# A change to a kernel

A Trainium2 kernel in Tile. Each change is traced through the code before it is run; then its result is given, and at the end why.

## The inputs

From the reference program:

~~~python
D_MODEL = 1024
BATCH = 1
SEQ = 512
DEPTH = 2
N_EVEN = (DEPTH + 1) // 2
N_ODD = DEPTH // 2
GRID_W = 64
CONV_DIM = 512
CONV_WIDTH = 31
SSM_DIM = 512
SSM_GROUP = 16
SSM_GROUPS = SSM_DIM // SSM_GROUP
SSM_STATE = 64
MIX_DIM = CONV_DIM + SSM_DIM
AB_IN_DIM = 2 * CONV_DIM + SSM_DIM
NA_HEADS = 16
NA_HEAD_DIM = D_MODEL // NA_HEADS
NA_WIN_ROWS = 8
NA_WIN_COLS = 16
FFN_DIM = -(-(8 * D_MODEL) // (3 * 256)) * 256
NORM_EPS = 1e-6
LN_EPS = 1e-5
MASK_VALUE = -1e30
kernel_name = 'hybrid_conv_s5_natten_encoder'
~~~

The reference program's inputs, by name, type and shape:

~~~text
x: float32 [1, 512, 1024]
mix_norm: float32 [2, 1024]
ffn_norm: float32 [2, 1024]
ffn_w_gate: float32 [2, 1024, 2816]
ffn_w_up: float32 [2, 1024, 2816]
ffn_w_down: float32 [2, 2816, 1024]
ab_w_in: float32 [1, 1024, 1536]
conv_w: float32 [1, 31, 512]
conv_b: float32 [1, 512]
conv_ln_g: float32 [1, 512]
conv_ln_b: float32 [1, 512]
ssm_lambda_re: float32 [1, 2, 32, 64]
ssm_lambda_im: float32 [1, 2, 32, 64]
ssm_log_step: float32 [1, 2, 32]
ssm_b_re: float32 [1, 2, 32, 64, 16]
ssm_b_im: float32 [1, 2, 32, 64, 16]
ssm_c_re: float32 [1, 2, 32, 16, 64]
ssm_c_im: float32 [1, 2, 32, 16, 64]
ssm_d: float32 [1, 512]
ssm_glu_w: float32 [1, 512, 512]
ssm_glu_b: float32 [1, 512]
ab_w_out: float32 [1, 1024, 1024]
na_w_qkv: float32 [1, 1024, 3072]
na_q_norm: float32 [1, 64]
na_k_norm: float32 [1, 64]
na_rpb: float32 [1, 16, 15, 31]
na_w_out: float32 [1, 1024, 1024]
~~~

## The kernel

This version passes the check below. Parts that the changes do not touch are left out, as marked.

~~~python
from collections import deque
from contextlib import ExitStack
import concourse.bass as bass
import concourse.tile as tile
from concourse import mybir
from concourse._compat import with_exitstack
from concourse.masks import make_identity
F32 = mybir.dt.float32
F32R = mybir.dt.float32r
I32 = mybir.dt.int32
AF = mybir.ActivationFunctionType
ALU = mybir.AluOpType
AX = mybir.AxisListType
PSUM = bass.MemoryType.PSUM
DRAM = bass.MemoryType.DRAM
# ... lines 16 to 21 stand in the diff
LNA, MAH = (1, 3, 5), (0, 1, 2)
KW, VW = 64, 64
ZT, ZC = 500, -1000
MIDS = (2, 0, 3, 1)
P = 128
D = 1024
KD = 8
S = 512
NF = 22
G = 32
# ... lines 32 to 44 left out
class Weights:
    RAW, HL = 3, 3
    def __init__(self, nc, pool, aps, whole=0):
# ... lines 48 to 50 left out
        self.on_pool, self.charge = (), None
    def load(self):
# ... lines 53 to 56 left out
        a, b = ap.shape[1], ap.shape[2]
        t = self.pool.tile([P, a, b], F32, tag="wraw", name="wraw", bufs=self.RAW)
# ... lines 59 to 61 left out
    def split(self):
# ... lines 63 to 72 left out
        hi = self.pool.tile(list(raw.shape), F32R, tag="whi", name="whi", bufs=self.HL)
        lo = self.pool.tile(list(raw.shape), F32R, tag="wlo", name="wlo", bufs=self.HL)
        self.nc.scalar.activation(out=hi, in_=raw, func=AF.Copy)
        eng = self.nc.gpsimd if i in self.on_pool else self.nc.vector
        eng.tensor_tensor(out=lo, in0=raw, in1=hi.bitcast(F32), op=ALU.subtract)
        if eng is self.nc.vector and self.charge is not None:
            self.charge(1200)
# ... lines 80 to 82 left out
    def next(self):
        i = self.pos
        while self.n_hl <= i:
            self.split()
        self.pos += 1
        return self.hl.pop(i)
    def ahead(self):
        if self.hold:
            while self.n_raw < self.pos + self.RAW:
                self.load()
            return
        while self.n_hl < min(self.pos + self.HL - 1, len(self.aps)):
            self.split()
@with_exitstack
def tile_hybrid_encoder(ctx, tc, x, mix_norm, ffn_norm, ffn_w_gate, ffn_w_up, ffn_w_down,
# ... lines 98 to 102 left out
    V, A, PE, PL = nc.vector, nc.scalar, nc.tensor, nc.gpsimd
# ... lines 104 to 136 left out
    const = ctx.enter_context(tc.tile_pool(name="const", bufs=1))
    xp = ctx.enter_context(tc.tile_pool(name="xp", bufs=1))
    wp = ctx.enter_context(tc.tile_pool(name="wp", bufs=1))
    sm = ctx.enter_context(tc.tile_pool(name="sm", bufs=1))
    dr = ctx.enter_context(tc.tile_pool(name="dr", bufs=1, space=DRAM))
    ctx.enter_context(tc.manual_schedule())
    NIN = 12
    W = Weights(nc, wp, seq, NIN)
    psp = ctx.enter_context(tc.tile_pool(name="psp", bufs=1, space=PSUM))
    def psa(name="psa"):
        return psp.tile([P, 512], F32, tag="a", name=name, bufs=4)
    def psb(name="psb"):
        return psp.tile([P, 512], F32, tag="b", name=name, bufs=4)
# ... lines 150 to 161 left out
    def tmp(shape, tag, bufs=2, dt=F32):
        return sm.tile(shape, dt, tag=tag, name=tag, bufs=bufs)
# ... lines 164 to 174 left out
    def rsqrt(v, n, add, scale):
        a = tmp([P, n], "rs_a")
        i1 = tmp([P, n], "rs_i1", dt=I32)
        i2 = tmp([P, n], "rs_i2", dt=I32)
        y = tmp([P, n], "rs_y", bufs=3)
        t = tmp([P, n], "rs_t")
        V.tensor_scalar(out=a, in0=v, scalar1=scale, scalar2=add, op0=ALU.mult, op1=ALU.add)
        V.tensor_scalar(out=i1, in0=a.bitcast(I32), scalar1=1, scalar2=None,
                        op0=ALU.logical_shift_right)
        V.tensor_scalar(out=i2, in0=i1, scalar1=-1.0, scalar2=1597463007.0,
                        op0=ALU.mult, op1=ALU.add)
# ... lines 186 to 192 left out
    def bcast(r, half=False):
        ps = psb("bc")
        for j in range(4):
            dg = tmp([P, P], "diag")
            V.tensor_scalar(out=dg, in0=ident, scalar1=r[:, j:j + 1], scalar2=None, op0=ALU.mult)
            PE.matmul(out=ps[:, j * P:(j + 1) * P], lhsT=ones, rhs=dg, start=True, stop=True)
        b = tmp([P, S], "rstdB", bufs=1)
        A.activation(out=b, in_=ps, func=AF.Copy)
        return b
    def split_x(src, gain, hi, lo):
        A.activation(out=hi, in_=src, func=AF.Copy, scale=gain)
        V.scalar_tensor_tensor(out=lo, in0=src, scalar=gain, in1=hi.bitcast(F32),
                               op0=ALU.mult, op1=ALU.subtract)
    class Ssq:
        def __init__(self):
            self.acc = None
        def add(self, xt):
            sq = tmp([P, S], "sq")
            A.activation(out=sq, in_=xt, func=AF.Square)
            if self.acc is None:
                self.acc = sq
            else:
                acc = tmp([P, S], "sqacc")
                V.tensor_tensor(out=acc, in0=self.acc, in1=sq, op=ALU.add)
# ... lines 217 to 225 left out
    class Background:
# ... lines 227 to 229 left out
        def add(self, gen, lane=None):
            self.jobs.append((gen, lane))
            return gen
        def step(self):
# ... lines 234 to 237 left out
            try:
                self.credit -= next(self.jobs[self.turn][0])
            except StopIteration:
                self.jobs.pop(self.turn)
        def tick(self, ns):
            self.credit = min(self.credit, CAP) + ns * self.share
            while self.credit > 0 and (self.jobs or self.fill):
                if self.jobs:
                    self.step()
                else:
                    self.step_fill()
        def step_fill(self):
            try:
                self.credit -= next(self.fill[0])
            except StopIteration:
                self.fill.pop(0)
        def charge(self, ns):
            self.credit -= ns
        def finish(self, gen):
            while any(g is gen for g, _ in self.jobs):
                self.step()
            while any(g is gen for g in self.fill):
                self.step_fill()
    bgV = Background(1.0)
    W.charge = bgV.charge
    def tick(ns):
        bgV.tick(ns)
    def cost(n, rate=0.96):
        return 75.0 + n / rate
    mixp = ctx.enter_context(ExitStack())
    mp = mixp.enter_context(tc.tile_pool(name="mp", bufs=1))
    early = ExitStack()
# ... lines 270 to 278 stand in the diff
        for v in shape[1:]:
            n *= v
        half[0] ^= 1
        t = work[:, half[0], 0:n]
        if len(shape) == 3:
            return t.rearrange("p (a b) -> p a b", a=shape[1])
        return t.rearrange("p (a b c) -> p a b c", a=shape[1], b=shape[2])
    vecs = pt([NROW, P], "vecs", ep)
    work = pt([P, 2, 512], "work", ep)
    AC = pt([P, G, NCH + 4], "AC")
# ... lines 289 to 291 left out
    un = half_xgl[:, 0].rearrange("p (g j c) -> p g j c", g=G, j=4)
    ppb = half_xgl[:, 1].rearrange("p (s q g n) -> p s q g n", s=2, q=2, g=4)
    lam = pt([96, 2, 64], "lam", ep)
    lst = pt([96, 2], "lst", ep)
    cwn = ep.tile([TAPS, 4, P], F32, tag="vt", name="cwn", bufs=2)
    xn, xpair = [], []
    xr = x[0].rearrange("(k t) d -> t k d", t=LCH)
    def load_x(j):
        if j % 2 == 0:
            xpair.append(pt([P, 2, D], ("U", "an")[j // 2]))
# ... lines 302 to 305 left out
    def load_vec(eng, r0, src):
        v = src.rearrange("l (k p) -> (l k) p", p=P)
        eng.dma_start(out=vecs[r0:r0 + v.shape[0]], in_=v)
# ... lines 309 to 314 left out
    A.activation(out=un[:, 0, 0], in_=ones[:, 0:16], func=AF.Silu)
    for _ in range(3):
        W.load()
    phases = [pt([P, 3, 256], "phase0", ep), xp.tile([P, 3, 256], F32, tag="x8", name="phase1")]
    braw = [phases[0].rearrange("p q n -> p (q n)")[:, 0:512].rearrange("p (g c) -> p g c", c=16),
            pt([P, G, 16], "braw1", ep)]
    for r, src in ((0, ssm_b_re), (1, ssm_b_im)):
        for d in range(2):
            nc.sync.dma_start(out=braw[r][64 * d:64 * d + 64], in_=src[0, d].rearrange("g n c -> n g c"))
# ... lines 324 to 330 left out
    cnat = wp.tile([P, 2, 4, 2, 64], F32, tag="wlo", name="cnat", bufs=3)
# ... lines 332 to 334 left out
    dcol = pt([P, G], "dcol", ep)
    PL.memset(dcol, 0.0)
    PL.dma_start(out=dcol[112:128], in_=ssm_d[0].rearrange("(g c) -> c g", g=G))
    dmask = pt([P, 16], "dmask", ep)
    PL.affine_select(out=dmask, in_=ones[:, 0:16], pattern=[[-1, 16]], compare_op=ALU.is_equal,
                     fill=0.0, base=-112, channel_multiplier=1)
    wpad = pt([P, 4, WPAD], "wpad")
    wv = pt([P, G, NLAG], "wv")
    mask16 = pt([P, 16], "mask16")
    pair = wpad.rearrange("p t s -> p (t s)")[:, 0:P]
    PL.memset(wpad, 0.0)
    wd = dr.tile([512, WPAD], F32, name="wd")
    CB = [pt([P, 2, 4, 2, 16], f"CB{i}", ep) for i in range(2)]
# ... lines 348 to 361 stand in the diff
        return ep.tile([P, n], F32, tag=f"pg{n}_{pc[0]}", name="pg")
    def tt(o, a, b, op):
        V.tensor_tensor(out=o, in0=a, in1=b, op=op)
        return cost(o.free_size())
# ... lines 366 to 372 left out
        V.scalar_tensor_tensor(out=o, in0=a, scalar=s, in1=b, op0=op0, op1=op1)
        return cost(o.free_size())
    def g_exp(o, v, w):
        tp = pbt([P, 5, w])
# ... lines 377 to 379 left out
        yield ts(n, t, MAGIC, None, ALU.subtract, None)
# ... lines 381 to 388 left out
    def g_sincos(si, co, th, w):
        tp = pbt([P, 5, w])
        t, r, z, s, c = (tp[:, i] for i in range(5))
        yield ts(t, th, 0.15915494309189535, MAGIC, ALU.mult, ALU.add)
        yield ts(t, t, MAGIC, None, ALU.subtract, None)
# ... lines 394 to 397 left out
        yield tt(z, r, r, ALU.mult)
# ... lines 399 to 407 left out
        yield tt(s, s, s, ALU.mult)
        yield ts(co, s, -2.0, 1.0, ALU.mult, ALU.add)
    def g_cmul(o_r, o_i, ar, ai, br, bi, t1, t2):
        yield tt(t1, ar, br, ALU.mult)
        yield tt(t2, ai, bi, ALU.mult)
        yield tt(o_r, t1, t2, ALU.subtract)
        yield tt(t1, ar, bi, ALU.mult)
        yield tt(t2, ai, br, ALU.mult)
        yield tt(o_i, t1, t2, ALU.add)
    def g_lockstep(*gens):
        gens = list(gens)
        while gens:
            for g in list(gens):
                try:
                    yield next(g)
                except StopIteration:
                    gens.remove(g)
    def g_params():
        lr, li = par[:, 0], par[:, 1]
        dt = pg()
        th, si, co = (pg(3 * G).rearrange("p (a g) -> p a g", a=3) for _ in range(3))
        x1 = pg(2 * G).rearrange("p (a g) -> p a g", a=2)
        yield from g_exp(dt, par[:, 2], G)
        yield tt(x1[:, 0], lr, dt, ALU.mult)
        yield tt(th[:, 0], li, dt, ALU.mult)
# ... lines 433 to 435 left out
        yield from g_lockstep(g_exp(*(v.rearrange("p a g -> p (a g)") for v in (m8, x1)), 2 * G),
                              g_sincos(*(v.rearrange("p a g -> p (a g)") for v in (si, co, th)), 3 * G))
        V.memset(pw[:, 0, 0], 1.0)
        V.memset(pw[:, 1, 0], 0.0)
        ar, ai = pw[:, 0, 1], pw[:, 1, 1]
        yield tt(ar, m8[:, 0], co[:, 0], ALU.mult)
        yield tt(ai, m8[:, 0], si[:, 0], ALU.mult)
        V.memset(et[:, 0, 0], 1.0)
        V.memset(et[:, 1, 0], 0.0)
        V.tensor_copy(out=et[:, 0, 1], in_=co[:, 1:3])
        V.tensor_copy(out=et[:, 1, 1], in_=si[:, 1:3])
        t1, t2, den, cr, ci, pr = (pg() for _ in range(6))
        t3, t4 = pg(), pg()
        u1, u2 = (pg(4 * G).rearrange("p (e g) -> p e g", e=4) for _ in range(2))
        def g_coef():
            yield tt(den, lr, lr, ALU.mult)
            yield tt(t1, li, li, ALU.mult)
            yield ts(pr, ar, 1.0, None, ALU.subtract, None)
            yield tt(den, den, t1, ALU.add)
            yield tt(t1, pr, lr, ALU.mult)
            yield tt(t2, ai, li, ALU.mult)
            V.reciprocal(out=den, in_=den)
            yield 280
            yield tt(t3, ai, lr, ALU.mult)
            yield tt(t4, pr, li, ALU.mult)
            yield tt(t1, t1, t2, ALU.add)
            yield tt(t3, t3, t4, ALU.subtract)
            yield tt(cr, t1, den, ALU.mult)
            yield tt(ci, t3, den, ALU.mult)
        def g_pow():
            for base, n in ((1, 1), (2, 2), (4, 4)):
                sh = [P, n, G]
                br, bi = (pw[:, q, base].unsqueeze(1).to_broadcast(sh) for q in range(2))
                yield from g_cmul(pw[:, 0, base + 1:base + 1 + n], pw[:, 1, base + 1:base + 1 + n],
                                  pw[:, 0, 1:1 + n], pw[:, 1, 1:1 + n], br, bi, u1[:, 0:n], u2[:, 0:n])
# ... lines 471 to 487 stand in the diff
        for base, n in ((1, 1), (2, 2), (4, 3)):
            br, bi = (v[:, base].unsqueeze(1).to_broadcast([P, n, 2 * G]) for v in ev)
# ... lines 490 to 513 stand in the diff
    V.tensor_copy(out=par, in_=pp0[:, 0:96].rearrange("p (a g) -> p a g", a=3))
    ps = psb("vec0")
    PE.transpose(out=ps[:, 0:16], in_=vecs[0:16], identity=ident[0:16, 0:16])
    A.activation(out=col[:, 0:16], in_=ps[:, 0:16], func=AF.Copy)
# ... lines 518 to 524 stand in the diff
    for j in range(4):
        for k in range(KD):
            PE.transpose(out=pxs[k][:, j * P:(j + 1) * P], in_=xn[j][:, k * P:(k + 1) * P], identity=ident)
    for k in range(KD):
        t = xtile("xT")
        A.activation(out=xg[:, k], in_=pxs[k], func=AF.Copy, scale=col[:, R_MIX0 + k:R_MIX0 + k + 1])
        A.activation(out=t, in_=pxs[k], func=AF.Copy)
        xT.append(t)
    kd = dr.tile([8, 16, 1024], F32, name="kd")
    kf = half_xgl[:, 0, 0:1024].rearrange("p (d g c) -> p d g c", d=2, g=G)
    def piece_t(i):
        for q in range(2):
            ps = psb("P")
            for g in range(4):
                PE.transpose(out=ps[:, g * P:(g + 1) * P],
                             in_=PB[i][:, q, g].rearrange("p b c -> p (b c)"), identity=ident)
            A.activation(out=ppb[:, i % 2, q], in_=ps.rearrange("p (g n) -> p g n", g=4), func=AF.Copy)
    def make_cb(i):
# ... lines 543 to 549 stand in the diff
        pk = psb("K")
        for g in range(4):
            for q in range(2):
                w = pb[:, q, g].rearrange("p b c -> p (b c)")
                for c in range(0, P, KW):
                    PE.matmul(out=pk[c:c + KW, g * 32:g * 32 + 32], lhsT=w[:, c:c + KW],
                              rhs=cb[:, q, g].rearrange("p d c -> p (d c)"),
                              start=(q == 0), stop=(q == 1))
        A.activation(out=kf[:, :, g0:g0 + 4],
                     in_=pk[:, 0:128].rearrange("p (g d c) -> p d g c", g=4, d=2), func=AF.Copy)
    pu = [psa("u") for _ in range(4)]
    for i in range(4):
        w = W.next()
        W.ahead()
        if i == 0:
            ss = tmp([P, 4], "hrs", 1)
# ... lines 566 to 568 left out
        for kk in range(2):
            k = 2 * i + kk
            for j in range(4):
                c = slice(j * P, (j + 1) * P)
                PE.matmul(out=pu[j], lhsT=xg[:, k, c], rhs=w[:, kk], start=(k == 0), stop=(k == 7))
        if i == 1:
# ... lines 575 to 580 stand in the diff
            ps = psb("vec")
            PE.transpose(out=ps[:, 0:NROW], in_=vecs, identity=ident[0:NROW, 0:NROW])
            for t in range(4):
                PE.transpose(out=ps[:, 64 + t * TAPS:64 + (t + 1) * TAPS], in_=cwn[:, t],
                             identity=ident[0:TAPS, 0:TAPS])
            A.activation(out=col[:, 16:NROW], in_=ps[:, 16:NROW], func=AF.Copy)
            A.activation(out=wpad[:, :, 8:8 + TAPS],
                         in_=ps[:, 64:64 + 4 * TAPS].rearrange("p (t j) -> p t j", t=4), func=AF.Copy)
            nc.sync.dma_start(out=wd.rearrange("(t p) s -> p t s", t=4), in_=wpad)
            wdb = wd[:, :]
            for t in range(LCH):
                p0 = 64 * (t % 2) + 16 * (t // 2)
                nc.sync.dma_start(out=wv[p0:p0 + 16],
                                  in_=bass.AP(tensor=wdb.tensor, offset=wdb.offset + t,
                                              ap=[[WPAD, 16], [16 * WPAD, G], [1, NLAG]]))
            A.activation(out=hgb, in_=col[:, R_GB:R_GB + 4], func=AF.Copy, scale=0.5)
        if i == 2:
            for r in range(2):
                ps = psb("ct")
# ... lines 600 to 607 stand in the diff
            for v, q, r, sg in ((0, 0, 0, 1.0), (0, 1, 1, 1.0), (1, 0, 1, -1.0), (1, 1, 0, 1.0)):
                A.activation(out=low[v][:, :, :, q], in_=et[:, r, :, 0].rearrange("p e g -> p g e"), func=AF.Copy,
                             scale=sg)
    for j in range(4):
# ... lines 612 to 614 left out
        else:
            A.activation(out=un[:, :, j], in_=v, func=AF.Copy, scale=rs0[:, j:j + 1])
    an = pt([P, G, 4, 16], "an")
    def proj(gate):
        po_ = [psa("zg" if gate else "za") for _ in range(4)]
        for i in range(4):
            w = W.next()
            W.ahead()
            order = [(kk, j) for j in range(4) for kk in range(2)]
            if i == 3 and not gate:
                bgV.credit = ZC
            for kk, j in order if i == 3 else sorted(order):
                k = 2 * i + kk
                c = slice(j * P, (j + 1) * P)
                PE.matmul(out=po_[j], lhsT=xg[:, k, c], rhs=w[:, kk], start=(k == 0), stop=(k == 7))
                if k == 7:
                    v = po_[j].rearrange("p (g c) -> p g c", c=16)
                    z = an[:, :, j]
                    if gate:
                        A.activation(out=z, in_=v, func=AF.Tanh, scale=hrs[:, j:j + 1])
                        A.activation(out=z, in_=z, func=AF.Identity, scale=hrs[:, j:j + 1],
                                     bias=hrs[:, j:j + 1])
                    else:
                        V.tensor_tensor(out=z, in0=z, in1=v, op=ALU.mult)
                        bgV.charge(610)
                tick(ZT if i == 3 and not gate else 650)
                yield 1
    def g_proj():
        yield from proj(True)
        yield from proj(False)
    proj_all = g_proj()
    tca = pt([P, 2, 2, 2, 16, NLAG], "tca")
# ... lines 647 to 649 left out
    def g_tc(n):
# ... lines 651 to 653 left out
        for c in range(16):
            A.activation(out=t[:, :, :, c], in_=wvs[:, :, n:n + 2], func=AF.Copy, scale=mask16[:, c:c + 1])
            yield 1
    def make_tc(n):
        if n != TCV:
            for _ in g_tc(n):
                pass
            return
        t = slots[n // 2 % 3]
        for i in range(2):
            tcs[n + i] = t[:, :, i]
# ... lines 665 to 670 stand in the diff
    def heavy(n):
        for _ in range(n):
            if next(proj_all, 0) == 0:
                return
    U = pt([P, G, NCH], "U")
    def to_chunks(src, dst):
        tick(2000)
        for b in range(4):
            for t2 in range(2):
                h = slice(64 * t2, 64 * t2 + 64)
# ... lines 681 to 685 left out
                A.activation(out=dst[h, b * 8:b * 8 + 8], in_=ps[0:64].rearrange("p (g k) -> p g k", g=8),
                             func=AF.Copy)
    S2 = pt([P, 2, G, NCH], "S2")
    PL.memset(S2[0:64, :, :, 0:1], 0.0)
    PL.memset(S2[64:128, :, :, NCH - 1:NCH], 0.0)
    decays = tmp([P, 2, 4, NCH], "rstdB", 1)
    PL.memset(decays[:, :, :, 0:1], 0.0)
    vin, phase, states = {}, {}, {}
    def run(*gens):
        for g in gens:
            for _ in g:
                pass
    def g_turn(i):
        e = phases[i % 2]
        phase[i] = e
        sh = [P, 4, 8, 16]
        gs = slice(4 * i, 4 * i + 4)
        w = [pbt(sh) for _ in range(2)]
        for r in range(2):
            high = et[:, r, :, 1, gs].rearrange("p e g -> p g e").unsqueeze(3).to_broadcast(sh)
            lo = low[r][:, gs].rearrange("p g b q -> p g (b q)").unsqueeze(2).to_broadcast(sh)
            yield tt(w[r], high, lo, ALU.mult)
        yield tt(e[:, 1:3].rearrange("p q (n b) -> p n b q", b=8),
                 w[0].rearrange("p g a (b q) -> p (g a) b q", q=2),
                 w[1].rearrange("p g a (b q) -> p (g a) b q", q=2), ALU.add)
    def scan_tables(i):
        e = phase[i]
        A.activation(out=e[:, 0], in_=e[:, 2], func=AF.Copy, scale=-1.0)
        A.activation(out=decays[:, i % 2, :, 1:], in_=m8[:, 1, 4 * i:4 * i + 4].unsqueeze(2).to_broadcast([P, 4, NCH - 1]),
                     func=AF.Copy)
    def g_scan(i):
        gs = slice(4 * i, 4 * i + 4)
        e = phase.pop(i)
        v, dk = vin.pop(i), decays[:, i % 2]
        m = work.rearrange("p o (q n) -> p o q n", q=2)
        z = tmp([P, 2, 256], "sqacc")
        def rows_of(first, do, dq):
            s0 = e[:, first]
            return bass.AP(tensor=s0.tensor, offset=s0.offset, ap=[list(s0.ap[0]), [256 * do, 2], [256 * dq, 2], [1, 256]])
        yield tt(m, rows_of(1, -1, 1), v.unsqueeze(1).to_broadcast([P, 2, 2, 256]), ALU.mult)
        yield tt(v, m[:, :, 0], m[:, :, 1], ALU.add)
        for q in range(2):
            V.tensor_tensor_scan(out=z[:, q], data0=dk.rearrange("p g k -> p (g k)"), data1=v[:, q],
                                 initial=0.0, op0=ALU.mult, op1=ALU.add)
            yield cost(256)
        yield tt(m, rows_of(1, 1, -1), z.unsqueeze(1).to_broadcast([P, 2, 2, 256]), ALU.mult)
        mv = m.rearrange("p o q (g k) -> p o q g k", k=NCH)[:, :, :, :, 0:NCH - 1]
        if i == NPC - 1:
            yield tt(S2[0:64, :, gs, 1:NCH], mv[0:64, :, 0], mv[0:64, :, 1], ALU.add)
            yield tt(S2[64:128, :, gs, NCH - 2::-1], mv[64:128, :, 0], mv[64:128, :, 1], ALU.add)
            return
        sv = v.rearrange("p q (g k) -> p q g k", k=NCH)[:, :, :, 0:NCH - 1]
        yield tt(sv, mv[:, :, 0], mv[:, :, 1], ALU.add)
        states[i] = sv
    def put_states(i):
        gs = slice(4 * i, 4 * i + 4)
        sv = states.pop(i)
        A.activation(out=S2[0:64, :, gs, 1:NCH], in_=sv[0:64], func=AF.Copy)
        A.activation(out=S2[64:128, :, gs, NCH - 2::-1], in_=sv[64:128], func=AF.Copy)
    def piece_v(i):
        g0 = 4 * i
        pp = ppb[:, i % 2]
        pv = psb("v")
        for q in range(2):
            for g in range(4):
                for c in range(0, P, VW):
                    PE.matmul(out=pv[c:c + VW, (q * 4 + g) * 64:(q * 4 + g + 1) * 64], lhsT=pp[:, q, g, c:c + VW],
                              rhs=U[:, g0 + g] if c == 0 else U[:, g0 + g, ::-1], start=True, stop=True)
        v = ep.tile([P, 2, 256], F32, tag="vt", name="vt", bufs=2)
        A.activation(out=v, in_=pv.rearrange("p (q n) -> p q n", q=2), func=AF.Copy)
        vin[i] = v
    piece_t(1)
    to_chunks(un, U)
    piece_k(0)
    piece_k(1)
# ... lines 761 to 774 stand in the diff
            piece_k(i + 2)
        if i + 4 < NPC:
            make_cb(i + 4)
        heavy(HV[1])
        if i + 1 < NPC:
# ... lines 780 to 787 stand in the diff
            make_pb(i + 4)
        if i == 1:
            V.tensor_tensor(out=gqk, in0=col[:, R_QK:R_QK + 1], in1=col[:, R_QK + 1:R_QK + 2], op=ALU.mult)
            V.tensor_reduce(out=mask16, in_=ident.rearrange("p (b c) -> p c b", c=16), axis=AX.X, op=ALU.add)
        if i > 1:
            for _ in range(6):
                next(tc_early, 0)
# ... lines 795 to 807 stand in the diff
        return bass.AP(tensor=base.tensor, offset=base.offset + slot0 // 2 * 16 * 1024 + slot0 % 2 * 512,
                       ap=[[1024, 16 * nj]] + ([[16 * 1024, pairs]] if pairs > 1 else []) + [[1, run]])
    kfr = kf.rearrange("p d g c -> p d (g c)")
    for t2 in range(2):
# ... lines 812 to 815 left out
    T = xp.tile([P, LCH, G, 16], F32, tag="xgl", name="T")
    T2 = T.rearrange("p (m o) g c -> p m o (g c)", o=2)
    nc.sync.dma_start(out=T[0:64].rearrange("p (m o) g c -> p m (o g c)", o=2), in_=kd_ap(0, 4, 4, 1024))
    for o in range(2):
        nc.sync.dma_start(out=T2[64:128, :, o], in_=kd_ap(1 + o, 4, 4))
    heavy(100)
# ... lines 822 to 839 stand in the diff
        nc.sync.dma_start(out=cbB[64 * h:64 * h + 64],
                          in_=bass.AP(tensor=src.tensor, offset=src.offset, ap=[[0, 64], [1, 256]]))
    job_q = {(i, hf): g_q(i, hf) for i, hf in ((0, 0), (2, 0), (0, 1), (2, 1), (1, 0), (3, 0), (1, 1), (3, 1))}
    bgV.fill += job_q.values()
    for _ in tc_early:
        pass
    slots.append(xp.tile([P, 2, 2, 16, NLAG], F32, tag="xgh", name="tcb"))
    tick(1000)
    make_tc(4)
    yc = pt([P, LCH, 16, 16], "an")
    lns = tmp([P, 4, LCH], "lns", 1)
    for b in range(4):
        ps = psa("conv")
        for gi in range(4):
            n = 4 * b + gi
            t = tcs.pop(n)
            for l in range(5):
                for h in range(2):
                    PE.matmul(out=ps[64 * h:64 * h + 64, gi * P:gi * P + P],
                              lhsT=AC[:, 16 * h + n, l:l + NCH],
                              rhs=t[:, h, :, 8 * l:8 * l + 8],
# ... lines 861 to 867 stand in the diff
        V.tensor_reduce(out=lns[:, b], in_=yc[:, :, gs].rearrange("p t g c -> p t (g c)"), axis=AX.X, op=ALU.add)
        bgV.charge(1200)
    yn = xp.tile([P, LCH, 16, 16], F32, tag="xgh", name="yn")
    def out_y(i, hq, between=None):
        for key in ((i, hq), (i + 2, hq)):
            if key in job_q:
                bgV.finish(job_q[key])
        ps = psb("y")
        for gi in range(4):
            if gi == 2 and between is not None:
                between()
            gs = [h * 16 + i * 8 + hq * 4 + gi for h in range(2)]
            o = [ps[64 * h:64 * h + 64, gi * P:(gi + 1) * P] for h in range(2)]
            for h, g in enumerate(gs):
                PE.matmul(out=o[h], lhsT=U[:, g], rhs=T[:, :, g], start=True, stop=False)
# ... lines 883 to 889 stand in the diff
    GC = 0.7978845608028654
    yg = pt([P, 4, S], "AC")
    def out_t(ct):
        ps = psb("yT")
        chan(yn, ct, ps)
        A.activation(out=yg[:, ct], in_=ps, func=AF.Copy)
    def g_gelu(ct):
        y = yg[:, ct]
        z = tmp([P, S], "sq")
        w = tmp([P, S], "sqacc")
        A.activation(out=z, in_=y, func=AF.Square)
        yield 1
        V.scalar_tensor_tensor(out=w, in0=z, scalar=1.0 / 0.044715, in1=y, op0=ALU.add, op1=ALU.mult)
        yield 1
        A.activation(out=w, in_=w, func=AF.Tanh, scale=0.044715 * GC)
        yield 1
        V.scalar_tensor_tensor(out=y, in0=w, scalar=1.0, in1=y, op0=ALU.add, op1=ALU.mult)
        yield 1
        A.activation(out=ygh[:, ct], in_=y, func=AF.Copy)
        yield 1
        V.tensor_tensor(out=ygl[:, ct], in0=y, in1=ygh[:, ct].bitcast(F32), op=ALU.subtract)
    def gelu(*cts):
        for _ in g_lockstep(*(g_gelu(ct) for ct in cts)):
            pass
    lnt = {}
    def ln_mean():
        ps = psa("mean")
# ... lines 917 to 919 left out
        q = tmp([P, LCH], "lnq", 1)
        for t0 in (0, 4):
            V.tensor_tensor(out=yv[:, t0:t0 + 4], in0=yv[:, t0:t0 + 4],
                            in1=ps[:, t0:t0 + 4].unsqueeze(2).to_broadcast([P, 4, 256]), op=ALU.subtract)
            for t in range(t0, t0 + 4):
                d = tmp([P, 256], "diag")
                A.activation(out=d, in_=yv[:, t], func=AF.Square, accum_out=q[:, t:t + 1])
        lnt["q"] = q
    def ln_scale():
        ps = psa("var")
        PE.matmul(out=ps[:, 0:LCH], lhsT=pair, rhs=lnt["q"], start=True, stop=True)
        r = rsqrt(ps[:, 0:LCH], LCH, 1e-5, 1.0)
        for t in range(LCH):
            if t in LNA:
                A.activation(out=yc[:, t], in_=yc[:, t], func=AF.Copy, scale=r[:, t:t + 1])
            else:
                V.tensor_scalar(out=yc[:, t], in0=yc[:, t], scalar1=r[:, t:t + 1], scalar2=None, op0=ALU.mult)
    def chan(src, ct, ps):
        h = slice(64 * (ct // 2), 64 * (ct // 2) + 64)
        gg = (ct % 2) * 8
# ... lines 940 to 942 left out
    def mix_tile(n):
        return lp.tile([P, 4, S], F32R, tag="Q", name=n, bufs=4)
    def out_a(ct):
        ps = psa("cT")
        chan(yc, ct, ps)
        y = tmp([P, S], ("sq", "sqacc")[ct % 2])
        A.activation(out=y, in_=ps, func=AF.Silu, scale=col[:, R_LG + ct:R_LG + ct + 1],
                     bias=col[:, R_LB + ct:R_LB + ct + 1])
        if ct in MAH:
            V.tensor_copy(out=mah[:, ct], in_=y)
        else:
# ... lines 954 to 973 stand in the diff
        W.ahead()
        for mi in range(2):
            m = 2 * p + mi
            if first:
                po[m] = ps_of("wo")
            c = slice(mi * P, mi * P + P)
# ... lines 980 to 988 left out
    for p2 in range(2):
        wh, wl = W.next()
        W.ahead()
        for mi in range(2):
            m = 2 * p2 + mi
            ps = psb("glu")
            for k in (0, 2, 1, 3):
                c = slice(mi * P, mi * P + P)
                mm3(ps, wh[:, k, c], wl[:, k, c], ygh[:, k], ygl[:, k], k == 0, k == 3)
            z = tmp([P, S], "sq")
            A.activation(out=z, in_=ps, func=AF.Tanh, scale=0.25, bias=hgb[:, m:m + 1])
            V.scalar_tensor_tensor(out=z, in0=z, scalar=1.0, in1=yg[:, m], op0=ALU.add, op1=ALU.mult)
            A.activation(out=mbh[:, m], in_=z, func=AF.Copy, scale=0.25)
            V.scalar_tensor_tensor(out=mbl[:, m], in0=z, scalar=0.25, in1=mbh[:, m].bitcast(F32),
                                   op0=ALU.mult, op1=ALU.subtract)
# ... lines 1004 to 1008 left out
        V.tensor_tensor(out=t, in0=po[m], in1=xT[m], op=ALU.add)
# ... lines 1010 to 1019 left out
    def ffn_up(fp, xh, xl, ssq):
        gh = fp.tile([P, NF, S], F32R, tag="gh", name="gh")
        gl = fp.tile([P, NF, S], F32R, tag="gl", name="gl")
        for m in range(NF):
            pz, pu = psa("gate"), psa("up")
            for o in (pz, pu):
                wh, wl = W.next()
                W.ahead()
# ... lines 1028 to 1033 left out
            z = fp.tile([P, S], F32, tag="fz", name="fz", bufs=2)
            u = fp.tile([P, S], F32, tag="fu", name="fu", bufs=2)
# ... lines 1036 to 1039 left out
            A.activation(out=gh[:, m], in_=u, func=AF.Copy)
            V.tensor_tensor(out=gl[:, m], in0=u, in1=gh[:, m].bitcast(F32), op=ALU.subtract)
        return gh, gl
    fstack = ExitStack()
    fp = fstack.enter_context(tc.tile_pool(name="fp", bufs=1))
# ... lines 1045 to 1048 left out
    dims = dict(t=8, r=8, c=8)
    for m in range(KD):
        ps = psa("dn")
        for a, b in ((0, 8), (8, 16), (16, 22)):
            wh, wl = W.next()
            W.ahead()
# ... lines 1055 to 1057 left out
        V.tensor_tensor(out=t.rearrange("p (c t r) -> p t r c", **dims),
                        in0=ps.rearrange("p (t r c) -> p t r c", **dims),
                        in1=x1[m].rearrange("p (t r c) -> p t r c", **dims), op=ALU.add)
# ... lines 1061 to 1065 left out
    ap_ = at.enter_context(tc.tile_pool(name="ap", bufs=1))
    qh, ql, kh, kl = (ap_.tile([P, KD, S], F32R, tag=n, name=n) for n in ("qh", "ql", "kh", "kl"))
    vt = ap_.tile([P, 4, D], F32, tag="vt", name="vt")
    rp = tmp([P, 8, 31], "diag")
# ... lines 1070 to 1072 left out
    tb2 = tmp([P, 31, 8], "diag")
    tb1 = tmp([P, 47, 8], "rstdB", 1)
    A.activation(out=tb2, in_=rp.rearrange("p r c -> p c r"), func=AF.Copy, scale=8.0)
    PL.memset(tb1, MASK8)
    A.activation(out=tb1[:, 15:31], in_=tb2[:, 7:23], func=AF.Copy)
    mask8 = tmp([P, 8, 64], "sq")
    PL.memset(mask8, MASK8)
    bd = dr.tile([P, 16, 640], F32, name="bd")
    def put(m0, n, c0, run, src, step, first):
        flat = src.rearrange("p c r -> p (c r)")
        f = flat[:, first:first + 1]
        nc.sync.dma_start(out=bd[:, m0:m0 + n, c0:c0 + run],
                          in_=bass.AP(tensor=f.tensor, offset=f.offset, ap=[list(f.ap[0]), [step, n], [1, run]]))
# ... lines 1086 to 1088 left out
    def ring(name, dt=F32):
        return ap_.tile([P, S], dt, tag="ring", name=name, bufs=6)
    def edges(src, alloc):
        parts = []
        for i in range(2):
            t = alloc("xe", F32R).rearrange("p (k c) -> p k c", k=4)
            for c0, s0 in ((0, 0), (64, 448)):
                A.activation(out=t[:, :, c0:c0 + 64],
                             in_=src[:, 4 * i:4 * i + 4, s0:s0 + 64].bitcast(F32), func=AF.Copy)
# ... lines 1098 to 1102 left out
    def qk_norm(qs, ssh, cg):
        r = rsqrt(ssh.rearrange("p j h -> p (j h)"), 32, 1e-6, 1.0 / 64)
        for j in range(4):
            v = qs[j].rearrange("p (h e) -> p h e", h=8)
            V.tensor_tensor(out=v, in0=v,
                            in1=r[:, j * 8:j * 8 + 8].unsqueeze(2).to_broadcast([P, 8, 64]), op=ALU.mult)
    def qk_post(qs, ssh, cg, psx):
        isq = cg < 2
        for hp in range(4):
# ... lines 1112 to 1115 left out
            if isq:
                pv = ps.rearrange("p (a l r) -> p a r l", l=16, r=8)[:, :, :, ::-1]
                hv, lv = (t[:, i].rearrange("p (a r l) -> p a r l", l=16, r=8) for t in (qh, ql))
                A.activation(out=hv, in_=pv, func=AF.Copy)
                V.tensor_tensor(out=lv, in0=pv, in1=hv.bitcast(F32), op=ALU.subtract)
# ... lines 1121 to 1128 left out
    def load_bias(hp):
        bt = ap_.tile([P, 2, 640], F32, tag="bt", name="bt", bufs=2)
# ... lines 1131 to 1134 left out
    def scores(u):
# ... lines 1136 to 1140 left out
        sl = [slice(64 * e, 64 * e + 64) for e in range(2)]
        ps = [sbank[(2 * u + e) % 4] for e in range(2)]
        c = slice(j * P, (j + 1) * P)
        kc = slice(k0, k0 + nk)
# ... lines 1145 to 1149 left out
        mn = tmp([P, 2], "mn", 4)
        sm_ = tmp([P, 2], "sm", 4)
        for e in range(2):
            x_ = e_t[:, e, 0:nk]
            V.tensor_tensor_reduce(out=x_, in0=ps[e][:, 0:nk],
                                   in1=bias[hp][:, e, BOFF[j]:BOFF[j] + nk], scale=-0.125,
                                   scalar=3.0e38, op0=ALU.add, op1=ALU.min, accum_out=mn[:, e:e + 1])
            A.activation(out=x_, in_=x_, func=AF.Exp, scale=-1.0,
                         bias=mn[:, e:e + 1], accum_out=sm_[:, e:e + 1])
        prob[u] = e_t, sm_
    def normalize(u):
        e_t, sm_ = prob[u]
        nk = NKEY[units[u][1]]
        ri = tmp([P, 2], "ri", 4)
        V.reciprocal(out=ri, in_=sm_)
# ... lines 1165 to 1167 left out
    def transp(u):
        hp, j = units[u]
        e_t, _ = prob.pop(u)
        ps = tbank[u % 2].rearrange("p (b e q) -> p b e q", b=2, e=2)
        pt_ = tmp([P, 2, 2, P], "sq")
# ... lines 1173 to 1175 left out
        if j in (1, 2):
            A.activation(out=pt_, in_=ps, func=AF.Copy)
# ... lines 1178 to 1181 left out
    def values(u):
        hp, j = units[u]
        pt_ = pts.pop(u)
        o = obank[hp % 2]
        for b, (c0, n, kt, p0) in enumerate(BLK[j]):
            for e in range(2):
                hc = (2 * hp + e) * 64
                PE.matmul(out=o[64 * e:64 * e + 64, j * P:(j + 1) * P], lhsT=vt[p0:p0 + n, kt, hc:hc + 64],
                          rhs=pt_[p0:p0 + n, b, e], start=(b == 0), stop=(b == 1))
        if j == 3:
            ov = o.rearrange("p (a r l) -> p a l r", l=16, r=8)[:, :, ::-1]
            hv, lv = (m_[:, hp].rearrange("p (a l r) -> p a l r", l=16, r=8) for m_ in (qh, ql))
            V.tensor_copy(out=hv, in_=ov)
            V.tensor_tensor(out=lv, in0=ov, in1=hv.bitcast(F32), op=ALU.subtract)
    for n, cg in enumerate(QKV_ORDER):
# ... lines 1197 to 1200 left out
        pq = [(psa if n % 2 == 0 else psb)("qkv") for _ in range(4)]
        for i in range(4):
            wh, wl = W.next()
            W.ahead()
# ... lines 1205 to 1208 left out
            if n == 5 and i == 0:
                A.activation(out=tmp([P, 2], "sm", 4), in_=ones[:, 0:2], func=AF.Exp)
            if n == 5 and i == 3:
                sbank += [psa("s") for _ in range(4)]
# ... lines 1213 to 1235 left out
        if rst is None:
            rst = rsqrt(s2.columns(NAT + [[(0, 0, 64), (64, 448, 64)]] + [[(0, a, P)] for a, _ in VSP]),
                        8, 1e-6, 1.0 / D)
        if isv:
            for j in range(4):
                A.activation(out=vt[:, j, (cg - 4) * 512:(cg - 3) * 512], in_=pq[j], func=AF.Copy,
                             scale=rst[:, 4 + j:5 + j])
        else:
            ssh = tmp([P, 4, 8], "ssh")
            qs = []
            for j in range(4):
                t = ring("qs")
                A.activation(out=t, in_=pq[j], func=AF.Copy, scale=rst[:, j:j + 1])
                sq = tmp([P, S], "sq")
                A.activation(out=sq, in_=t, func=AF.Square)
                V.tensor_reduce(out=ssh[:, j], in_=sq.rearrange("p (h e) -> p h e", h=8),
# ... lines 1252 to 1254 left out
    tbank += [psb("t") for _ in range(2)]
    obank += [psb("o") for _ in range(2)]
# ... lines 1257 to 1260 left out
    pw_ = {}
    def out_proj(m, k0, k1):
        if k0 == 0:
            pw_[m] = W.next() + (psa("wo"),)
            W.ahead()
        wh, wl, ps = pw_[m]
# ... lines 1267 to 1271 left out
        V.tensor_tensor(out=t, in0=ps, in1=t, op=ALU.add)
# ... lines 1273 to 1275 left out
    for s in range(2, NU + LV):
# ... lines 1277 to 1282 left out
        if 0 <= s - LV < NU:
            values(s - LV)
# ... lines 1285 to 1297 left out
    fp = fstack.enter_context(tc.tile_pool(name="fp1", bufs=1))
    gh, gl = ffn_up(fp, xh, xl, s3)
    xn3 = {}
    for h in range(2):
        for j in range(4):
# ... lines 1303 to 1306 left out
            t = fp.tile([P, 512], F32, tag="xn3", name="xn3", bufs=4)
            V.tensor_copy(out=t, in_=ps)
            xn3[h, j] = t
        pd = [psa("dn") for _ in range(4)]
        for i in range(NF // 2):
            wh, wl = W.next()
            W.ahead()
# ... lines 1314 to 1316 left out
            for kk, j in steps:
                k = 2 * i + kk
                c = slice(j * P, (j + 1) * P)
# ... lines 1320 to 1332 left out
def kernel(**inputs):
# ... lines 1334 to 1336 left out
    from concourse import mybir as _mybir
# ... lines 1338 to 1350 left out
~~~

## The check

Each version is built for the chip and then run in the instruction-level simulator with its race detector on. The run must end, and the outputs must be finite and agree with the reference within bounds. A version can fail by a data race, a semaphore race, a deadlock, NaN or inf, wrong values, a read of memory that it has not written, or a refusal by the build. The simulator fills memory that was never written with NaN and refuses most reads of bytes that still belong to an earlier tile. Tile gives a tile its slot at its first write; tiles of one tag take their slots in the order in which the code first writes them, while other ready work may be reordered; a deadlock over slots is found when the kernel is built. The race detector takes semaphore waits and drains, with what follows from them, as order. Queue order serves between TensorE's matmuls and transposes, except in the row-tile case below; on another engine it does not order a compute instruction's write after an earlier compute instruction's read, whatever the distance. It also counts as data races, when nothing orders them, two engines on one PSUM bank and 32-partition quadrant, reads included; two matmuls from different row tiles of one tiling mode into one bank and quadrant; and two Pool instructions in which different Q7 cores both read or both write the same 16 partitions, the cores being counted from each operand's start partition. A wait on an engine's compute instruction covers its earlier compute instructions. Most reads of SBUF or PSUM bytes last written under another tensor's name are refused, padding included.

## Change 1, to the kernel above

~~~diff
--- before.py
+++ after.py
@@ -16,6 +16,7 @@
 QKV_ORDER = (0, 2, 1, 3, 4, 5)
 CAP = 3000.0
 HV = (4, 4)
+TCONV = 1900
 TCV = 10
 QN, QT = 0, 2
 LN, LT, LV = 1, 4, 6
@@ -270,9 +271,6 @@
     ep = early.enter_context(tc.tile_pool(name="ep", bufs=1))
     def pt(shape, name, pool=None, dt=F32):
         return (pool or mp).tile(shape, dt, tag=name, name=name)
-    def big4(shape, i):
-        tag = ("whi", "wlo")[i % 2]
-        return wp.tile(shape, F32, tag=tag, name="pb", bufs=3)
     half = [0]
     def pbt(shape):
         n = 1
@@ -348,14 +346,14 @@
     for t in CB:
         PL.memset(t, 0.0)
     par = pt([P, 3, G], "par", ep)
-    CT = pt([P, 2, G, 16], "CT")
+    CT = pt([P, 8, 2, 4, 16], "CT")
     pw = pt([P, 2, 9, G], "pw", ep)
-    pwP = pt([P, 2, 8, G], "pwP", ep)
-    pwQ = pt([P, 2, 8, G], "pwQ")
+    pwP = pt([P, 2, G, 8], "pwP", ep)
+    pwQ = pt([P, 2, G, 8], "pwQ")
     et = pt([P, 2, 8, 2, G], "et", ep)
     m8 = pt([P, 2, G], "mag", ep)
     low = [tmp([P, G, 8, 2], "sq") for _ in range(2)]
-    bbar = [pt([P, G, 16], "bbar", ep), braw[1]]
+    bb, bbs, CTs = (wp.tile([P, 8, 2, 4, 16], F32, tag="wlo", name=n, bufs=3) for n in ("bb", "bbs", "CTs"))
     pc = [0]
     def pg(n=G):
         pc[0] += 1
@@ -471,17 +469,19 @@
         yield from g_lockstep(g_coef(), g_pow())
         f, b = slice(0, 64), slice(64, 128)
         for q in range(2):
-            V.tensor_copy(out=pwP[f, q].rearrange("p (t j) g -> p j t g", t=2),
+            V.tensor_copy(out=pwP[f, q].rearrange("p g (t j) -> p j t g", t=2),
                           in_=pw[f, q, 7::-1].rearrange("p (j t) g -> p j t g", t=2))
             yield cost(256)
-            V.tensor_copy(out=pwP[b, q].rearrange("p (t j) g -> p j t g", t=2),
+            V.tensor_copy(out=pwP[b, q].rearrange("p g (t j) -> p j t g", t=2),
                           in_=pw[b, q, 0:8].rearrange("p (j t) g -> p j t g", t=2))
             yield cost(256)
         yield from g_phase()
         sh = [P, G, 16]
         w1, w2 = pbt(sh), pbt(sh)
-        yield from g_cmul(bbar[0], bbar[1], cr.unsqueeze(2).to_broadcast(sh),
+        yield from g_cmul(bb[:, :, 0], bb[:, :, 1], cr.unsqueeze(2).to_broadcast(sh),
                           ci.unsqueeze(2).to_broadcast(sh), braw[0], braw[1], w1, w2)
+        A.activation(out=bbs[:, :, 0], in_=bb[:, :, 1], func=AF.Copy, scale=-1.0)
+        A.activation(out=bbs[:, :, 1], in_=bb[:, :, 0], func=AF.Copy)
     def g_phase():
         w1, w2 = pbt([P, 4, 2 * G]), pbt([P, 4, 2 * G])
         ev = [et[:, q].rearrange("p e a g -> p e (a g)") for q in range(2)]
@@ -490,24 +490,21 @@
             yield from g_cmul(ev[0][:, base + 1:base + 1 + n], ev[1][:, base + 1:base + 1 + n],
                               ev[0][:, 1:1 + n], ev[1][:, 1:1 + n], br, bi, w1[:, 0:n], w2[:, 0:n])
     NPC = 8
-    PB, PBS = {}, [P, 4, 8, 16]
-    def pb_parts(i):
-        g0 = i * 4
-        sh = [P, 4, 8, 16]
-        return [pwP[:, q, :, g0:g0 + 4].rearrange("p b g -> p g b").unsqueeze(3).to_broadcast(sh)
-                for q in range(2)] + [bbar[q][:, g0:g0 + 4].unsqueeze(2).to_broadcast(sh) for q in range(2)]
+    PB = {}
+    def fused(o, w, pw_, i, c, cs):
+        wr, wi = (pw_[:, q, 4 * i:4 * i + 4].rearrange("p g t -> p (g t)").unsqueeze(2).unsqueeze(1)
+                  .to_broadcast([P, 2, 32, 16]) for q in range(2))
+        v, vs = (a[:, i].rearrange("p q g c -> p (q g) c").unsqueeze(2).to_broadcast([P, 8, 8, 16])
+                 for a in (c, cs))
+        of = o.rearrange("p q g t c -> p (q g t c)")
+        sh = dict(a=8, t=8)
+        yield tt(of.rearrange("p (a t c) -> p a t c", **sh), wr, v, ALU.mult)
+        yield tt(w.rearrange("p (a t c) -> p a t c", **sh), wi, vs, ALU.mult)
+        yield tt(of, of, w, ALU.add)
     def make_pb(i):
-        PB[i] = big4([P, 2, 4, 8, 16], i)
-        for _ in g_pb(i):
+        PB[i] = wp.tile([P, 2, 4, 8, 16], F32, tag="whi", name="pb", bufs=3)
+        for _ in fused(PB[i], work.rearrange("p a b -> p (a b)"), pwP, i, bb, bbs):
             pass
-    def g_pb(i):
-        pb = PB[i]
-        wr, wi, br, bi = pb_parts(i)
-        for q, a, b, op in ((0, br, bi, ALU.subtract), (1, bi, br, ALU.add)):
-            w1, w2 = pbt(PBS), pbt(PBS)
-            yield tt(w1, wr, a, ALU.mult)
-            yield tt(w2, wi, b, ALU.mult)
-            yield tt(pb[:, q], w1, w2, op)
     V.tensor_copy(out=lam[64:96], in_=lst[64:96].unsqueeze(2).to_broadcast([32, 2, 64]))
     pp0 = psb("par")
     PE.transpose(out=pp0[:, 0:96], in_=lam.rearrange("p d n -> p (d n)"), identity=ident[0:96, 0:96])
@@ -518,7 +515,6 @@
     for g in (g_params(),):
         for _ in g:
             pass
-    make_pb(0)
     xT = []
     xg = xp.tile([P, KD, S], F32, tag="xgh", name="xg")
     pxs = [(psa if k < 4 else psb)("xT") for k in range(KD)]
@@ -543,7 +539,7 @@
         cb = CB[i % 2]
         for d in range(2):
             h = slice(64 * d, 64 * d + 64)
-            A.activation(out=cb[h, :, :, d], in_=CT[h, :, 4 * i:4 * i + 4], func=AF.Copy)
+            A.activation(out=cb[h, :, :, d], in_=CT[h, i], func=AF.Copy)
     def piece_k(i):
         g0 = 4 * i
         pb, cb = PB.pop(i), CB[i % 2]
@@ -575,6 +571,7 @@
             rs0 = rsqrt(ss, 4, 1e-6, 1.0 / D)
             hrs = tmp([P, 4], "hrs", 1)
             V.tensor_scalar(out=hrs, in0=rs0, scalar1=0.5, scalar2=None, op0=ALU.mult)
+            make_pb(0)
         if i == 1:
             make_pb(1)
             make_pb(2)
@@ -600,8 +597,10 @@
                 for t in range(4):
                     PE.transpose(out=ps[:, t * P:(t + 1) * P],
                                  in_=cnat[:, r, t].rearrange("p d n -> p (d n)"), identity=ident)
-                A.activation(out=CT[:, r], in_=ps.rearrange("p (g c) -> p g c", c=16), func=AF.Copy,
+                A.activation(out=CT[:, :, r], in_=ps.rearrange("p (i g c) -> p i g c", i=8, c=16), func=AF.Copy,
                              scale=-1.0 if r else 1.0)
+                A.activation(out=CTs[:, :, 1 - r], in_=ps.rearrange("p (i g c) -> p i g c", i=8, c=16), func=AF.Copy,
+                             scale=-1.0)
             make_cb(0)
             make_cb(1)
             piece_t(0)
@@ -665,6 +664,7 @@
             for h in range(2):
                 V.tensor_tensor(out=t[:, h, i], in0=wvs[:, h, n + i].unsqueeze(1).to_broadcast([P, 16, NLAG]),
                                 in1=mask16.unsqueeze(2).to_broadcast([P, 16, NLAG]), op=ALU.mult)
+        bgV.charge(3300)
     def g_tc_early():
         yield from g_tc(0)
         yield from g_tc(2)
@@ -761,14 +761,22 @@
     make_cb(2)
     make_cb(3)
     run(g_turn(0))
+    run(g_turn(1))
     make_pb(3)
-    run(g_turn(1))
     scan_tables(0)
     tc_early = g_tc_early()
+    f, b = slice(0, 64), slice(64, 128)
+    for q in range(2):
+        A.activation(out=pwQ[b, q].rearrange("p g t -> p t g"), in_=pw[b, q, 1:9], func=AF.Copy)
+        A.activation(out=pwQ[f, q].rearrange("p g t -> p t g"), in_=pw[f, q, 8:0:-1], func=AF.Copy)
     for i in range(NPC):
-        if i > 1:
+        if 1 < i < NPC:
             put_states(i - 2)
         piece_v(i)
+        scan = g_scan(i)
+        if i == NPC - 1:
+            for _ in range(4):
+                next(scan)
         heavy(HV[0])
         if i + 2 < NPC:
             piece_t(i + 2)
@@ -780,8 +788,7 @@
             scan_tables(i + 1)
         else:
             to_chunks(an, AC[:, :, 2:NCH + 2])
-            put_states(i - 1)
-        run(g_scan(i))
+        run(scan)
         if i + 2 < NPC:
             run(g_turn(i + 2))
         if i + 4 < NPC:
@@ -795,13 +802,9 @@
     for h in range(2):
         PL.tensor_tensor(out=pair[:, 64 * h:64 * h + 64], in0=ident[:, 0:64], in1=ident[:, 64:128], op=ALU.add)
     PL.tensor_scalar(out=pair, in0=pair, scalar1=1.0 / 512, scalar2=1.0, op0=ALU.mult, op1=ALU.mult)
-    dm = pt([P, G, 16], "bbar", ep)
+    dm = pt([P, G, 16], "dm", ep)
     PL.tensor_tensor(out=dm, in0=dcol.unsqueeze(2).to_broadcast([P, G, 16]),
                      in1=dmask.unsqueeze(1).to_broadcast([P, G, 16]), op=ALU.mult)
-    f, b = slice(0, 64), slice(64, 128)
-    for q in range(2):
-        A.activation(out=pwQ[b, q], in_=pw[b, q, 1:9], func=AF.Copy)
-        A.activation(out=pwQ[f, q], in_=pw[f, q, 8:0:-1], func=AF.Copy)
     PL.tensor_tensor(out=kf[:, 0], in0=kf[:, 0], in1=dm, op=ALU.add)
     def kd_ap(slot0, nj, pairs=1, run=512):
         base = kd[:, :, :]
@@ -822,18 +825,10 @@
     W.hold = False
     early.close()
     lp = mixp.enter_context(tc.tile_pool(name="lp", bufs=1))
-    Q = {i: lp.tile([P, 2, 8, 8, 16], F32, tag="Q", name="Q", bufs=4) for i in (0, 2, 1, 3)}
+    Q = {i: lp.tile([P, 2, 2, 4, 8, 16], F32, tag="Q", name="Q", bufs=4) for i in (0, 2, 1, 3)}
+    wq = wp.tile([P, 1024], F32, tag="whi", name="wq", bufs=3)
     def g_q(i, hf):
-        g0 = 8 * i + 4 * hf
-        sh = [P, 4, 8, 16]
-        w = [tmp(sh, "sq") for _ in range(2)]
-        wr, wi = (pwQ[:, r, :, g0:g0 + 4].rearrange("p t g -> p g t").unsqueeze(3).to_broadcast(sh)
-                  for r in range(2))
-        cr, ci = (CT[:, r, g0:g0 + 4].unsqueeze(2).to_broadcast(sh) for r in range(2))
-        for o, a, b, op in ((0, cr, ci, ALU.add), (1, ci, cr, ALU.subtract)):
-            yield tt(w[0], wr, a, ALU.mult)
-            yield tt(w[1], wi, b, ALU.mult)
-            yield tt(Q[i][:, o, 4 * hf:4 * hf + 4], w[0], w[1], op)
+        yield from fused(Q[i][:, hf], wq, pwQ, 2 * i + hf, CT, CTs)
     cbB = tmp([P, 16, 16], "rstdB", 1)
     for h in range(2):
         src = conv_b[0, 256 * h:256 * h + 256]
@@ -861,7 +856,9 @@
                               start=(l == 0), stop=(l == 4))
             if n % 2 and n + 5 < 16:
                 make_tc(n + 5)
-            tick(2200)
+            tick(TCONV)
+        if b == 2:
+            W.ahead()
         gs = slice(4 * b, 4 * b + 4)
         V.tensor_tensor(out=yc[:, :, gs], in0=ps.rearrange("p (g c t) -> p t g c", g=4, t=LCH),
                         in1=cbB[:, gs].unsqueeze(1).to_broadcast([P, LCH, 4, 16]), op=ALU.add)
@@ -883,7 +880,7 @@
             for r in range(2):
                 for h, g in enumerate(gs):
                     PE.matmul(out=o[h], lhsT=S2[:, r, g],
-                              rhs=Q[g // 8][:, r, g % 8].rearrange("p t c -> p (t c)"),
+                              rhs=Q[g // 8][:, hq, r, gi].rearrange("p t c -> p (t c)"),
                               start=False, stop=(r == 1))
         A.activation(out=yn[:, :, i * 8 + hq * 4:i * 8 + hq * 4 + 4],
                      in_=ps.rearrange("p (g t c) -> p t g c", g=4, t=LCH), func=AF.Copy)
@@ -954,20 +951,19 @@
             A.activation(out=mah[:, ct], in_=y, func=AF.Copy)
         V.tensor_tensor(out=mal[:, ct], in0=y, in1=mah[:, ct].bitcast(F32), op=ALU.subtract)
     out_y(0, 0)
+    bgV.finish(job_q[1, 0])
     ln_mean()
     out_y(0, 1)
-    for j in job_q.values():
-        bgV.finish(j)
-    W.ahead()
-    out_y(1, 0, ln_scale)
+    out_y(1, 0)
     out_y(1, 1)
+    ln_scale()
     ygs = mp.tile([P, 2, 4, S], F32R, tag="S2", name="ygs")
     ygh, ygl = ygs[:, 0], ygs[:, 1]
     mah, mal = mix_tile("mah"), mix_tile("mal")
+    for ct in (0, 2, 1, 3):
+        out_t(ct)
     for ct in range(4):
         out_a(ct)
-    for ct in (0, 2, 1, 3):
-        out_t(ct)
     po = {}
     def out_half(p, mh, ml, first, ps_of=None):
         wh, wl = W.next()
~~~

### Trace

1. The diff, in order.
- Constants: adds `TCONV = 1900`.
- Removes `big4`, which spread the `pb` tiles over tags `whi` and `wlo`.
- `CT` becomes [P,8,2,4,16], `pwP` and `pwQ` become [P,2,G,8]. `bbar` goes; `bb`, `bbs`, `CTs` join tag `wlo` (bufs=3).
- `g_params`: new `pwP` views, `g_cmul` into `bb`, two ACT copies into `bbs`.
- `pb_parts` and `g_pb` go; `fused` comes; `make_pb` uses tag `whi`.
- `make_pb(0)` moves into the `u` loop at i == 0.
- `make_cb` and the `ct` evacuation follow the `CT` layout; `CTs` is filled.
- `bgV.charge(3300)` in `make_tc`.
- Piece loop: `g_turn(1)` before `make_pb(3)`; the `pwQ` copies move ahead of the loop; `put_states` condition edited and its call in the `else` removed; the last scan is started early.
- `dm` gets its own tag.
- `Q` gets a new shape, `wq` takes tag `whi`, `g_q` uses `fused`.
- Convolution loop: `TCONV`, and `W.ahead()` at b == 2.
- `out_y` indexes Q anew; tail calls reordered.

2. Arithmetic of `fused`. It forms `of = wr*c + wi*cs`. For PB, c = (br, bi) and `bbs` = (-bi, br), giving wr·br − wi·bi and wr·bi + wi·br, as the removed `g_pb` did. For Q, CT = (ps0, −ps1); `CTs[:, :, 1 - r]` with scale −1 gives CTs[1] = −ps0 = −cr and CTs[0] = −ps1 = ci. The old ADD and SUBTRACT forms match.

3. Layouts. `pwP[f, q]` is [64,32,8]; `"p g (t j) -> p j t g"` gives [64,4,2,32], as its source does. With i = 0, 3, 7 the slices `4 * i:4 * i + 4` cover groups 0–3, 12–15, 28–31. `wr` has (2,32,16) elements with steps 0,1,0; `v` has (8,8,16); both walk 1024 elements in q,g,t,c order. Does the builder accept equal counts under different shapes, here and in `bb[:, :, 0]` [P,8,4,16] against [P,32,16]? No printed line decides that; each operand has at most three free dimensions, and the Trainium skill does not say what a builder compares. It stays a small risk.

4. Tag `wlo`. First writes run cnat, bb, bbs, CTs over 3 slots, so CTs needs cnat's slot. Its first write is the ACT copy in trip r = 0, while cnat's last read is the PE transposes of trip r = 1. Does that close a cycle? Those transposes need cnat and a second `psb("ct")`; tag `b` has 4 banks, and the earlier `xT` and `vec` tiles are read by ACT copies that precede this one. They need nothing from CTs, so PE can run ahead while ACT waits. So no cycle is shown, although how `manual_schedule` treats this is not printed.

5. Tag `whi`. PB 0, 1, 2 fill the 3 slots. `make_pb(3)` comes after `piece_k(0)` and `piece_k(1)`, the last readers of PB 0 and 1. In the loop, trip i calls `piece_k(i + 2)` before `make_pb(i + 4)`, so at most three are live. Later `wq` plus the two splits from `W.ahead()` (up to `pos + HL - 1`) make 3. The next split falls in `out_half`, after `out_y(1, 1)` has finished the last job that uses `wq`. Closed. CTs plus two `lo` tiles is likewise 3 in `wlo`.

6. Q order. `out_y` has g = 16h + 8i + 4hq + gi, so g // 8 = 2h + i, half hq, index gi. Job (i, hf) fills `Q[i][:, hf]` from piece 2i + hf. They agree. `bgV.finish(job_q[1, 0])` steps `fill[0]` until (1,0) is gone, which finishes the first five; later calls finish the others before their reads. `mah` and `mal` take Q slots only after all four `out_y` calls.

7. `pwQ` moved. `pw` is complete after `g_params`, which has been run to its end, and lives in `ep`, open at the new place. Reads come later through the fill jobs. Closed.

8. Early scan. At i = 7 four `next(scan)` calls do the multiply, the add and both `tensor_tensor_scan` steps. `vin[7]` exists from `piece_v(7)`, `phase[7]` from `run(g_turn(7))` at i = 5, and `scan_tables(7)` ran at i = 6. Until `run(scan)`, nothing printed writes `work` or `z`. Closed.

9. States. `g_scan(i)` for i < 7 ends with `states[i] = sv`; only i == 7 writes S2 directly. `put_states(i)` is the only writer of S2 columns 1..NCH−1 (and of the reversed columns on the upper half) for pieces 0–6. Before the change, trip 7 made two calls: `put_states(5)` at its top and `put_states(6)` in the `else`. Which calls remain?
- i = 2: `put_states(0)`.
- i = 4: `put_states(2)`.
- i = 7: `1 < 7 < 8` holds, so `put_states(5)`.
- The `else` now holds only `to_chunks(...)`.

`range(NPC)` still stops at 7, so no trip i = 8 calls `put_states(6)`. Could an omitted line do it? The loop body is wholly printed or in the diff. Unchanged omitted lines could not, since the old code already popped key 6 and `states.pop` would raise on a second call.

10. Consequence. Piece 6 is groups 24–27. The only other writers of S2 there are `PL.memset(S2[0:64, :, :, 0:1], 0.0)` and its twin for column NCH − 1. The rest of `S2[:, :, 24:28]` is never written under that name, and `S2` has its own tag in `mp`. In `out_y(1, 0)`, h = 1, gi = 0 gives g = 16 + 8 + 0 + 0 = 24, and the matmul takes `lhsT=S2[:, r, g]` over all 128 partitions and all columns. All four gi with h = 1 do the same. This read happens on every schedule. The NaN fill would go through PSUM into `yn` and the outputs if it were not caught at the read.

11. Remaining places. `dm` replaces a `bbar` tile of equal size in `ep`. `W.ahead()` at b == 2 stays within the slot counts of step 5. `ln_scale` moved after `out_y(1, 1)` still precedes `out_a`.

12. Ranking. The missing `put_states(6)` is certain and needs no timing; the shape question of step 3 and the slot order of step 4 are only possible faults at the build. The forecast is a failure in `out_y(1, 0)`, where a matmul reads columns of `S2` that nothing has written. It should appear as a read of unwritten memory; the same fault seen one step later would be NaN.

Verdict before the run: it reads memory that it has not written, or goes out of bounds (chance of passing: 4 in 100).

### Result

The version read memory that it had not written, or went out of bounds.

~~~text
RuntimeError: Attempt to read data for sbuf tensor S2_521 (id: 86) accessed memory that's partially uninitialized
~~~

## Trying a fix

Step 9 of the trace found this, and step 10 its read: the partially uninitialized tensor `S2_521` is `S2`, whose groups 24–27 miss `put_states(6)`. The deleted call in the `else` set it off. A repair can drain `states[6]` before `out_y(1, 0)`; trip 7 still holds its tile.

~~~diff
--- before.py
+++ after.py
@@ -789,4 +789,5 @@
         else:
             to_chunks(an, AC[:, :, 2:NCH + 2])
+            put_states(i - 1)
         run(scan)
         if i + 2 < NPC:
~~~

The restored call fills every missing column of groups 24–27 from `states[6]`. Piece 7 uses the other `vt` slot, and its early scan writes neither piece 6's tile nor those `S2` groups, so both orders agree. No tile or slot is added. The build already accepted the shapes of `fused`. What remains is a fault in the reordered tail, after the former stop, or a race reported only on a full run; that risk looks small. Chance of passing: 90 in 100.

The patched version passed the check.

The run confirms that restoring `put_states(i - 1)` removes the fault; the patched version was not run on a chip. This is a cure, since piece 6's real states reach `S2`. It takes back one line of the change, so trip 7 again has the two ACT copies of that call. The call could also stand right after the piece loop, before `early.close()`. The upper bound in `if 1 < i < NPC` stays redundant.

## Why change 1 failed

The rule is that most reads of SBUF or PSUM, the matmul's here among them, need an earlier write of the same bytes under the same tensor's name; it comes from the stated check. Before the change, the calls of `put_states` in the piece loop covered pieces 0–6 and `g_scan(7)` wrote piece 7 itself, so with the two memsets every column was filled.

By the code a chip would be harmed too (not run): the matmul would use leftover bytes in place of piece 6's states.

The trace in hindsight. Steps 9 and 10 decided it and hold: the remaining `put_states` calls were counted, piece 6 was left over, and the read was placed at g = 24. One side remark in step 10 is false: `S2` does not have a tag of its own in `mp`, since `ygs` is also given `tag="S2"`; but `ygs` comes after all four `out_y` calls, so the finding stands. Step 1 is wrong to put `make_pb(0)` at i == 0: the added line follows `hrs` under `if i == 1:`. The finding does not rest on that. Step 3's question about equal counts under different shapes and step 4's slot order for `CTs` are settled for the build and simulator by the patched version, which keeps those lines. Step 4 also rested on the unprinted behaviour of `manual_schedule`, and it said so. No second fault was claimed, and none showed.

To carry over. When a call that drains a software pipeline is removed and a loop guard is edited in the same change, list which piece each remaining trip stores and confirm that a trip, or a call after the loop, stores the last one before it is read.
